# A change to a kernel

A Trainium2 kernel in raw Bass. Each change is traced through the code before it is run; then its result is given, and at the end why.

## The inputs

From the reference program:

~~~python
D_MODEL = 1024
BATCH = 1
SEQ = 512
DEPTH = 1
MIX_WIDTH = D_MODEL
DIFF_WIDTH = MIX_WIDTH // 2
RET_WIDTH = MIX_WIDTH - DIFF_WIDTH
N_DIFF_HEADS = 4
DIFF_V_DIM = DIFF_WIDTH // N_DIFF_HEADS
DIFF_QK_DIM = DIFF_V_DIM // 2
N_RET_HEADS = 4
RET_V_DIM = RET_WIDTH // N_RET_HEADS
RET_QK_DIM = RET_V_DIM // 2
DIFF_QK_COLS = N_DIFF_HEADS * 2 * DIFF_QK_DIM
RET_QK_COLS = N_RET_HEADS * RET_QK_DIM
SPLIT_SIZES = (DIFF_QK_COLS, DIFF_QK_COLS, DIFF_WIDTH, RET_QK_COLS, RET_QK_COLS, RET_WIDTH, RET_WIDTH)
SPLIT_POINTS = (512, 1024, 1536, 1792, 2048, 2560)
IN_COLS = 3072
ROPE_THETA = 500000.0
ROPE_FRACTION = 4
RET_THETA = 10000.0
Q_BLOCK = 128
RET_CHUNK = 128
N_KEYS = 128
N_EXPERTS = N_KEYS * N_KEYS
PEER_HEADS = 8
PEER_TOPK = 16
PEER_KEY_DIM = 256
PEER_TOKEN_BLOCK = 128
EPS = 1e-6
CONV_W = D_MODEL
CONV_K = 3
M_HEADS = 8
M_V = D_MODEL
M_DV = M_V // M_HEADS
M_DK = M_DV // 2
M_QK = M_HEADS * M_DK
QK_CONV_K = 4
CHUNK = 64
P_HEADS = 8
P_TOPK = 16
P_DQ = 256
def setup_inputs(seed=0):
    out = dict(first_inputs(seed))
    for name, value in second_inputs(seed + 1).items():
        if name != "x":
            out[name + "_2"] = value
    return out
def setup_inputs(seed=0):
    import zlib
    import numpy as np
    out = dict(_drawn_inputs(seed))
    spreads = {}
    factors = {'diff_lambda': 3.338,
     'norm1_pre_2': 3.222,
     'norm1_post_2': 4.41,
     'b_igate_2': 64.0,
     'mh_norm_w_2': 6.051,
     'norm2_post_2': 8.0}
    for name, (base, spread) in spreads.items():
        noise = np.random.default_rng([zlib.crc32(name.encode()), seed]).standard_normal(out[name].shape)
        drawn = base * np.exp(spread * noise) if base else spread * noise
        out[name] = __import__('jax').numpy.asarray(drawn.astype(out[name].dtype))
    for name, factor in factors.items():
        out[name] = (out[name] * factor).astype(out[name].dtype)
    return out
~~~

## The kernel

This version passes the check below. Parts that the changes do not touch are left out, as marked.

~~~python
import itertools
from contextlib import ExitStack
import numpy as np
import concourse.bass as bass
from concourse import mybir
F32 = mybir.dt.float32
BF16 = mybir.dt.bfloat16
U32 = mybir.dt.uint32
ALU = mybir.AluOpType
ACT = mybir.ActivationFunctionType
AX = mybir.AxisListType.X
P = 128
D = 1024
T = 512
TB = T // P
DC = D // P
# ... lines 17 to 23 left out
NK = 128
# ... lines 25 to 27 left out
SLAB = DC * 512
HALF = SLAB // 2
GB = 2
RING = 6
# ... lines 32 to 35 left out
DT = (TB - GB) * P
TILES = NK
BODY = 4
CK = 32
CHUNKS = NK // CK
STEPS = CK // BODY
# ... lines 42 to 46 left out
TURN = 16
# ... lines 48 to 50 left out
assert 2 * FIRST_PAIR[CHUNKS] == RING * UNITS and SGROUPS == BODY * STEPS
# ... lines 52 to 58 left out
N_IN1, N_OUT1, N_WQ, N_Z, N_ADA, N_CONV, N_QK, N_V, N_O, N_BR, N_OUT2 = 6, 2, 4, CK // 4, 12, 6, 2, 2, 2, 8, 2
N_EXP = TILES // 2 - N_Z
LATE = CK - 4 * ROUNDS
# ... lines 62 to 66 left out
S_EXP1 = S_WQ1 + N_WQ + N_Z
S_CONV = S_EXP1 + N_EXP
S_QK2 = S_CONV + N_CONV
# ... lines 70 to 73 left out
S_WQ2 = S_OUT2 + N_OUT2
S_EXP2 = S_WQ2 + N_WQ + N_Z
N_SLABS = S_EXP2 + N_EXP
def pair_dots_at(tile):
    c, t = divmod(tile, CK)
    if tile < 0:
        return []
    return [FIRST_PAIR[c] + q for q in range(PASS_PAIRS[c]) if q * CK // PASS_PAIRS[c] == t]
# ... lines 82 to 96 left out
def build(nc, d, out):
    with ExitStack() as ctx:
# ... lines 99 to 104 left out
        x_res = sb("x_res", [P, TB, D])
        xn = sb("xn", [P, TB, D])
        hT = sb("hT", [P, DC, T])
        wring = sb("wring", [P, PAIR, SLAB])
        NRING, NSPREAD = RING * 2 * D, 2 * DT * CK
# ... lines 110 to 113 left out
        zeros = sb("zeros", [1, P + 512], BF16)
# ... lines 115 to 129 left out
        proj = ps("proj", [P, 4, 512])
# ... lines 131 to 134 left out
        rows = part(ring, 0, NRING).rearrange("p (r n) -> p r n", r=RING)
# ... lines 136 to 138 left out
        act_z = hT[:, 0:2, 0:DT]
        coef_t = hT[:, 2:4, 0:DT]
        first_coefs = hT[:, 0:4, 0:DT]
        first_z = part(ring, NRING + NSPREAD // 2, CK * DT).rearrange("p (i t) -> p i t", t=DT)
        hot1 = hT[:, 4:4 + PARTS, 0:TG * CK].bitcast(BF16).rearrange("p c (k t n u) -> p c k t n u", k=2, n=CK, u=2)
        onehot1 = hT[:, 7, 0:TG * CK].bitcast(BF16).rearrange("p (k t n u) -> p k t n u", k=2, n=CK, u=2)
        rest = hT[:, 7, 0:DT]
# ... lines 146 to 160 left out
        gain2 = part(ring, 26624, D)
# ... lines 162 to 198 left out
        late = part(ring, NRING, 2 * D).rearrange("p (k n) -> p k n", k=2)
        mod1 = part(ring, NRING + 2 * D, 2 * D).rearrange("p (k n) -> p k n", k=2)
        scaled = part(ring, NRING + 4 * D, TB * D).rearrange("p (b n) -> p b n", b=TB)
        early = part(ring, NRING + 8 * D, GB * D).rearrange("p (b n) -> p b n", b=GB)
        mod2 = part(ring, 24576, 3 * D).rearrange("p (k n) -> p k n", k=3)
# ... lines 204 to 225 left out
        mhg = part(work, 4096, D)
        post = part(work, 4096, 2 * D).rearrange("p (k n) -> p k n", k=2)
# ... lines 228 to 257 left out
        sq_done, b_arg, z_ready = sem("sq_done"), sem("b_arg"), sem("z_ready")
# ... lines 259 to 263 left out
        mm_done, mm_free = sem("mm_done"), sem("mm_free")
# ... lines 265 to 279 left out
        slot_free, acc_done, acc_free = sem("slot_free"), sem("acc_done"), sem("acc_free")
# ... lines 281 to 292 left out
        ada_dram = nc.dram_tensor("ada_rows", (1, 6 * D), F32).ap()
        def peer_sum(tb):
            return gathered[:, tb, :].rearrange("p (k n) -> p k n", k=2) if tb < GB else proj[:, 2 * (tb - GB):2 * (tb - GB) + 2, :]
# ... lines 296 to 305 left out
        def conv_at(job):
            return obk[:, job - 4, :] if job in (4, 5) else proj[:, job % 4, :]
        def out_row(tb):
            return hT[:, 2 * tb:2 * tb + 2, :]
# ... lines 310 to 316 left out
        TR_T1 = TR_F1 + 8
        TR_N2 = TR_T1 + 2
        TR_YM = TR_N2 + 8
        TR_F2 = TR_YM + 8
        TR_T2 = TR_F2 + 8
        @block.sync
        def _(sp):
            def quarter(q):
                return wring[:, q // 2, q % 2 * HALF:(q % 2 + 1) * HALF]
            for n, (a, b) in enumerate(XT_LOADS):
                sp.dma_start(hT[:, a:b, :], d["xT"][:, a:b, :]).then_inc(in_xT[n], 16)
                if n < 2:
                    sp.dma_start(quarter(0)[:, 512 * a:512 * b], d["slabs"][0, :, 512 * a:512 * b]).then_inc(slab_head[n], 16)
                elif n == 2:
                    sp.dma_start(quarter(0)[:, 512 * a:512 * b], d["slabs"][0, :, 512 * a:512 * b]).then_inc(slab[0], 16)
                else:
                    sp.dma_start(quarter(1), d["slabs"][1]).then_inc(slab[1], 16)
            for tb in range(TB):
                sp.dma_start(x_res[:, tb, :], d["x"][tb * P:(tb + 1) * P, :]).then_inc(in_x[tb], 16)
            for q in (2, 3):
                sp.dma_start(quarter(q), d["slabs"][q]).then_inc(slab[q], 16)
            def reload(first, n, whole):
                with sp.Fori(0, n // PAIR) as it:
                    pair = it + first // PAIR
                    for q in range(2 * PAIR):
                        sp.wait_ge(mm_done, pair * 8 + (4 * (q // 2) + 4 if whole else 2 * q + 2))
                        sp.dma_start(quarter(q), d["slabs"][bass.ds(pair * 4 + (q + 4), 1)].rearrange("s p n -> (s p) n")).then_inc(slab[q], 16)
            reload(S_IN1, N_IN1, True)
            reload(S_ADA, N_ADA, False)
            reload(S_OUT1, N_OUT1, True)
# ... lines 347 to 354 stand in the diff
                sp.wait_ge(out_ready, n + 1)
                sp.dma_start(out[tb * P:(tb + 1) * P, :], x_res[:, tb, :]).then_inc(stored, 16)
            sp.wait_ge(stored, 16 * TB)
        @block.gpsimd
        def _(pool):
            flat = eid[:, :, :].rearrange("p s b -> p (s b)")
            def gather_row(layer, k, r):
                pool.sem_inc(paced, 1)
                pool.indirect_dma_start(
                    rows[:, r, :], None, d[f"experts{layer + 1}"],
                    bass.IndirectOffsetOnAxis(idx[:, k, r:r + 1], 0)).then_inc(row[r], 16)
            def gather_first(layer):
                pool.wait_ge(eid_first, layer + 1)
                pool.tensor_copy(idx[:, 0, 0:GROUP], flat[:, 0:GROUP]).then_inc(idx_first, 1)
# ... lines 369 to 372 left out
            def gather(layer):
# ... lines 374 to 383 left out
                with pool.Fori(0, UNITS // 2 - 1) as it:
                    for k in range(2):
                        unit(it * 2 + (k + 2), k, RING)
# ... lines 387 to 416 left out
        def _(pe):
# ... lines 418 to 434 left out
            def token_major(first, n, lhs):
                with pe.Fori(0, n // PAIR) as it:
                    pair = it + first // PAIR
# ... lines 438 to 440 left out
            def token_block(pair, k, tb, lhs, job):
# ... lines 442 to 444 left out
                for c in range(DC):
                    if tb == 0 and c == DC // 2:
                        half_landed(2 * k + 1, pair)
                    m = pe.matmul(proj[:, job % 4, :], lhs[:, c, tb * P:(tb + 1) * P],
                                  wring[:, k, c * 512:(c + 1) * 512], start=(c == 0), stop=(c == DC - 1))
                m.then_inc(mm_done, 1)
            def transposed_tile(k, j, rhs):
                for c in range(DC):
                    at = (j * DC + c) * P
                    m = pe.matmul(proj[:, j, :], wring[:, k, at:at + P], rhs[:, c, :],
                                  start=(c == 0), stop=(c == DC - 1))
                m.then_inc(mm_done, 1)
            def all_read(first):
                pe.wait_ge(mm_free, 4 * first + 4)
            def transposed_slab(k, pair, rhs=hT):
# ... lines 460 to 464 left out
            def transposed(first, n, rhs):
                with pe.Fori(0, n // PAIR) as it:
                    for k in range(PAIR):
                        transposed_slab(k, it + first // PAIR, rhs)
# ... lines 469 to 472 left out
            for c in range(DC):
# ... lines 474 to 476 left out
                elif c == 2:
                    half_landed(0, S_IN1)
                elif c == DC // 2:
                    half_landed(1, S_IN1)
                for tb in range(TB):
                    m = pe.matmul(proj[:, tb, :], hT[:, c, tb * P:(tb + 1) * P], wring[:, 0, c * 512:(c + 1) * 512],
                                  start=(c == 0), stop=(c == DC - 1))
                    if c == DC - 1:
                        m.then_inc(mm_done, 1)
            pe.wait_ge(in_ident, 16)
            for s in range(1, N_IN1):
                for tb in range(TB):
                    token_block(S_IN1 + s // PAIR, s % PAIR, tb, hT, 4 * (s % PAIR) + tb)
# ... lines 490 to 494 left out
            def modulation(rows):
                for n in rows:
                    pair, k = divmod(S_ADA + n, PAIR)
                    for half in range(2):
# ... lines 499 to 503 left out
                        m.then_inc(mm_done, 2)
            def scores(n):
# ... lines 506 to 510 left out
                for m in range(2):
                    q = slice(QK * m, QK * m + QK)
                    s = pe.matmul(proj[:, 2 * (n % 2) + m, :], dqT[q, h, tb * P:(tb + 1) * P], dkT[q, h, :],
# ... lines 514 to 539 left out
            def ret_scores(h):
                q = slice(QK * (h % 2), QK * (h % 2) + QK)
                for j in range(TB):
                    if h:
                        pe.wait_ge(rp_ready, TB * (h - 1) + j + 1)
                    pe.matmul(proj[:, j, :], rqkT[q, 2 + h // 2, j * P:(j + 1) * P], rqkT[q, h // 2, :],
# ... lines 546 to 564 left out
            def out_half(half, tb):
                pe.wait_ge(tr_free, TR_MIX + half * TB + tb + 1)
                for c in range(4 * half, 4 * half + 4):
                    m = pe.matmul(proj[:, tb, :], hT[:, c, tb * P:(tb + 1) * P], wring[:, 0, c * 512:(c + 1) * 512],
                                  start=(c == 0), stop=(c == DC - 1))
                if half:
                    m.then_inc(mm_done, 1)
# ... lines 572 to 592 left out
            for n in range(TB, N_OUT1 * TB):
                token_block(S_OUT1 // PAIR, n // TB, n % TB, hT, n)
# ... lines 595 to 598 left out
            def route(layer, first, job, norm):
                half_landed(2 * first % 4, 2 * first // 4)
                for blocks in (range(TB - 1), range(TB - 1, TB)):
# ... lines 602 to 605 left out
                    for m in range(2):
                        bank_free(4 * first + m)
                        for c in range(DC):
                            w = (m * DC + c) * P
                            i = pe.matmul(proj[:, m, at], wring[:, 0, w:w + P], hT[:, c, at], start=(c == 0), stop=(c == DC - 1))
                        if blocks[0]:
                            i.then_inc(mm_done, 1)
# ... lines 613 to 623 left out
                for h in range(1, PH):
                    half = 2 * first + head_half(h)
                    half_landed(half % 4, half // 4)
                    for m in range(2):
                        bank_free(2 * half + m)
                        transposed_tile(half % 4 // 2, 2 * (half % 2) + m, hT)
                        if m:
                            key_scores(2 * h)
                        elif h % 2:
                            key_scores(2 * h - 1)
                    if h % 2:
                        more_tiles(first, h - 1, h)
                        key_scores(2 * h + 1)
                        more_tiles(first, h, h + 1)
            def expert_tile(k, j, of=range(DC)):
                for c in of:
                    at = j * D + c * P
                    m = pe.matmul(proj[:, j, 0:DT], wring[:, k, at:at + P], hT[:, c, GB * P:T],
                                  start=(c == 0), stop=(c == DC - 1))
                if c == DC - 1:
                    m.then_inc(mm_done, 1)
            def more_tiles(first, a, b):
                for t in range(a, b):
                    n = 4 * first + tile_job(t)
                    if t % 2 == 0:
# ... lines 649 to 659 stand in the diff
                pe.wait_ge(spread_free, grp + 1)
                for t in range(TG):
                    for c in range(PARTS):
                        m = pe.matmul(tps[:, k, t * CK:(t + 1) * CK], paired2[:, k, t // 2, :, t % 2] if t < pairs else hot2[:, k, t, :],
                                      hot1[:, c, k, t // 2, :, t % 2],
                                      start=(c == 0), stop=(c == PARTS - 1))
                m.then_inc(spread_done, 1)
            def choices(layer, job):
                pe.wait_ge(key_free, layer * HP + HP + 4)
                pe.wait_ge(choice_set, layer + 1)
                for b in range(TB - GB):
                    transposes(job + b, [choice[:, GB + b, c, :] for c in range(3)])
            def experts(layer, first, job):
                pe.wait_ge(tr_free, job + 2)
# ... lines 674 to 676 left out
                    if half == 0:
                        if t % 2 == 0:
                            half_landed(n // 2 % 4, n // 8)
                        bank_free(n)
                    expert_tile(n // 4 % 2, n % 4, range(4 * half, 4 * half + 4))
                    spread_group(g + layer * CHUNKS * SGROUPS, g % 2, ON_DVE)
                def spread_step(it, c, j):
                    if c < CHUNKS:
                        n = it * BODY + j
                        spread_group(n + (layer * CHUNKS + c) * SGROUPS, j % 2)
                def dots_tile(tile, j):
                    k, at = j // 2, (j % 2) * HALF
                    pe.wait_ge(z_act, tile + (layer * (TILES - CK) - CK - 1 + 4))
                    for c in range(DC):
# ... lines 691 to 706 stand in the diff
                            if j % 2 == 0:
                                half_landed(2 * k + j // 2, it + first // PAIR)
                            sum_tile(it * PAIR * BODY + (k * BODY + j), first_coefs[:, j, :], k, j * D, 1)
                            spread_step(it * PAIR + k, 1, j)
                half_landed(0, (first + CK // BODY) // PAIR)
                dots_tile(CK, 0)
                for c in range(1, CHUNKS):
                    def step(it, last):
                        pair = it + (first + CK // BODY) // PAIR + (c - 1) * STEPS
                        for j in range(BODY):
                            if j < BODY - 1:
                                half_landed(j + 1, pair)
                            elif not last:
                                half_landed(0, pair + 1)
# ... lines 721 to 733 stand in the diff
            more_tiles(S_WQ1, LATE - 1, LATE)
            experts(0, S_EXP1, TR_T1)
            all_read(S_CONV)
            for n in range(2):
                half_landed(n, S_CONV // PAIR)
            for n, blocks in enumerate((ENDS[:GB], ENDS[GB:])):
                at = slice(blocks[0] * P, (blocks[-1] + 1) * P)
                for tb in blocks:
                    job = ENDS.index(tb)
                    pe.wait_ge(xn_ready, TB + job + 1)
                    for k in range(2):
                        transposes(TR_N2 + 2 * job + k, [opened_at(tb)[:, (4 * k + c) * P:(4 * k + c + 1) * P] for c in range(4)])
                pe.wait_ge(tr_free, TR_N2 + 4 * n + 4)
                for j in range(6):
                    if j == 4 and n == 0:
                        half_landed(2, S_CONV // PAIR)
                    for c in range(DC):
                        w = (j % 4 * DC + c) * P
                        m = pe.matmul(conv_at(j)[:, at], wring[:, j // 4, w:w + P], hT[:, c, at], start=(c == 0), stop=(c == DC - 1))
                    if n:
                        m.then_inc(mm_done, 1)
            half_landed(3, S_CONV // PAIR)
            for j in (2, 3):
                bank_free(4 * S_CONV + 4 + j)
                transposed_tile(1, j, hT)
            transposed(S_CONV + PAIR, N_CONV - PAIR, hT)
            pe.wait_ge(in_lstm, 16 * 4)
            for g in range(2):
                for c in range(DC):
                    m = pe.matmul(obk[0:MH, g, :], wif[:, c, g * MH:(g + 1) * MH], hT[:, c, :],
# ... lines 764 to 766 left out
            transposed(S_QK2, N_QK, hT)
# ... lines 768 to 776 left out
            def lstm_scores(h):
                q = slice(QK * (h % 2), QK * (h % 2) + QK)
                for s in range(TB):
                    if h:
                        pe.wait_ge(p_ready, TB * (h - 1) + s + 1)
                    pe.matmul(proj[:, s, s * P:T], kT2[q, h // 2, s * P:(s + 1) * P], qT2[q, h // 2, s * P:T],
# ... lines 783 to 794 left out
            for k in range(N_V):
                for tb in range(TB):
                    token_block(S_V2 // PAIR, k, tb, hT, 4 * k + tb)
# ... lines 798 to 803 left out
            def output_half(n):
# ... lines 805 to 808 left out
                for c in range(4 * half, 4 * half + 4):
                    m = pe.matmul(tps[:, 1, :], hT[:, c, tb * P:(tb + 1) * P], wring[:, 0, c * 512:(c + 1) * 512],
                                  start=(c == 0), stop=(c == DC - 1))
                if half:
                    m.then_inc(mm_done, 1)
# ... lines 814 to 824 left out
            for tb in range(TB):
                token_block(S_O2 // PAIR, 1, tb, hT, 4 + tb)
            for tb in range(TB):
                ym_transposes(0, tb)
            def branch_tile(pair, k, j):
# ... lines 830 to 832 left out
                transposed_tile(k, j, (hT, yaT, hT, ymT)[j])
# ... lines 834 to 841 left out
            with pe.Fori(1, N_BR // PAIR) as it:
                for k in range(PAIR):
                    for j in range(4):
                        branch_tile(it + S_BR // PAIR, k, j)
# ... lines 846 to 852 left out
            route(1, S_WQ2, TR_F2, 2)
            more_tiles(S_WQ2, PH, LATE - 1)
            choices(1, TR_T2)
            more_tiles(S_WQ2, LATE - 1, LATE)
            experts(1, S_EXP2, TR_T2)
        @block.scalar
        def _(act):
            steps = Count(act, act_s)
            act.dma_start(gcol, d["attn_norm_g"]).then_inc(in_g1, 16)
            act.dma_start(ident[:, :], d["ident"]).then_inc(in_ident, 16)
            act.dma_start(iota, d["iota"]).then_inc(in_cst, 16)
            def root(dst, src, n, done):
                act.activation(dst, src, ACT.Sqrt, bias=epsc, scale=1.0 / n).then_inc(done, 1)
            def rms(tb, src):
                dst = xn[:, tb, :]
                steps.inc(act.activation(dst if len(src.shape) == 2 else dst.rearrange("p (k n) -> p k n", k=2), src, ACT.Square,
                                         accum_out=ss[:, tb:tb + 1]))
                steps.wait()
# ... lines 871 to 877 stand in the diff
                    act.wait_ge(z_ready, z)
                return act.activation(junk(k), halved((scaled if k else x_res)[:, tb, :]), ACT.Square, scale=D ** -0.5,
                                      accum_out=meanq[:, k, tb:tb + 1])
            def both_roots(at, n):
                act.wait_ge(b_arg, n)
                act.activation(roots[:, 0, at], meanq[:, 0, at], ACT.Sqrt, bias=epsc)
                act.activation(roots[:, 1, at], bothq[:, at], ACT.Sqrt, bias=epsc2).then_inc(rms_done, 1)
            def turned(job, n, dst):
                for j in range(n):
                    act.wait_ge(tr_done, job + j + 1)
                    act.activation(dst(j), tps[:, (job + j) % 2, :].rearrange("p (c t) -> p c t", c=4),
                                   ACT.Copy).then_inc(tr_free, 1)
            def block_turned(job, n, tb):
                turned(job + 2 * n, 2, lambda j: hT[:, 4 * j:4 * j + 4, tb * P:(tb + 1) * P])
            def norm_turned(job, t):
                turned(job, 2 * TB, lambda j: t[:, 4 * (j % 2):4 * (j % 2) + 4, (j // 2) * P:(j // 2 + 1) * P])
            def take(s, tb, dst, func):
                act.wait_ge(mm_done, 4 * s + tb + 1)
                act.activation(dst, proj[:, tb, :], func, scale=rstd[:, tb:tb + 1]).then_inc(mm_free, 1)
# ... lines 897 to 932 left out
            def exps(n):
# ... lines 934 to 936 left out
                for m in range(2):
                    e = act.activation(prob[:, n % 2, m, :], proj[:, 2 * (n % 2) + m, :], ACT.Exp,
# ... lines 939 to 969 left out
            act.wait_ge(mm_done, 4 * S_OUT1)
            act.activation(ada_parts, obk[:, 1, :].rearrange("p (k n) -> p k n", k=2), ACT.Copy).then_inc(mm_free, 4 * N_ADA)
            turned(TR_MIX, 2 * TB, lambda j: hT[:, 4 * (j // TB):4 * (j // TB) + 4, (j % TB) * P:(j % TB + 1) * P])
# ... lines 973 to 976 left out
            def route(layer, first, func):
                for h in range(PH):
                    for m in range(2):
                        g, n = 2 * h + m, 4 * first + 2 * head_half(h) + m
                        act.wait_ge(mm_done, n + 1)
                        act.wait_ge(key_done, layer * HP + g + 1)
                        act.activation(qT[:, g % 4, :], proj[:, n % 4, :], ACT.Copy).then_inc(mm_free, 1)
                    if h % 2:
                        more_gelus(first, h - 1, h + 1, func)
            def more_gelus(first, a, b, func):
                for t in range(a, b):
                    n = 4 * first + tile_job(t)
                    act.wait_ge(mm_done, n + 1)
                    act.activation(first_z[:, t, :], proj[:, n % 4, 0:DT], func).then_inc(mm_free, 1)
# ... lines 991 to 997 left out
            def spread_take(layer, c, g, k, token):
                act.wait_ge(spread_done, g + ((layer * CHUNKS + c) * SGROUPS + 1 + 2))
                act.activation(spread[:, c % 2, bass.ds(token, TG), :], tps[:, k, 0:TG * CK].rearrange("p (t n) -> p t n", t=TG),
# ... lines 1001 to 1010 left out
            def tile_gelu(layer, tile, j, func):
                act.wait_ge(z_done, tile + (layer * (TILES - CK) + 1 - CK))
                act.wait_ge(coef_t_ready, tile + (layer * TILES + 1))
                act.activation(act_z[:, j % 2, :], obk[:, j % 2, 0:DT], func).then_inc(z_act, 1)
            def ada(first, n):
                return ada_dram[0:1, first * D:(first + n) * D].to_broadcast([P, n * D])
            def experts(layer, first, job, func, dense_squares):
# ... lines 1018 to 1027 left out
                def spread_round(it, opening):
                    for g in range(RGROUPS):
                        n = it * RGROUPS + g
                        token = it * (RGROUPS * TG) + g * TG
# ... lines 1032 to 1036 left out
                        if g % 2 == 0 and (g or not opening):
                            t = LATE + 4 * it + g // 2 - 1
                            more_gelus(first, t, t + 1, func)
                        if g % 4 == 1:
                            row_gelu(layer, (it + ROUTED) * RING + g // 4 * GROUP, GROUP, func)
                for it in range(ROUNDS):
                    spread_round(it, it == 0)
                more_gelus(first, CK - 1, CK, func)
                spread_take(layer, 0, SGROUPS - 1, (SGROUPS - 1) % 2, DT - TG)
                for c in range(CHUNKS):
                    if c + 1 < CHUNKS:
                        hot2_group(layer, c + 1, 0, 0, 0, range(TG))
                    if c:
                        act.wait_ge(coef_t_ready, layer * TILES + c * CK + 2)
                    if c == 1:
                        act.wait_ge(mm_done, 4 * first + CK - 2)
                    if c + 1 == CHUNKS:
                        late_loads(layer)
                    for tile in range(CK):
                        it, j = divmod(tile, TURN)
                        if c:
                            tile_gelu(layer, tile + c * CK, j, func)
                        if c + 1 < CHUNKS and tile:
                            taken(layer, c, tile - 1)
                        if c + 1 < CHUNKS and tile + 1 < CK:
                            hot2_group(layer, c + 1, tile + 1, (tile + 1) % 2, (tile + 1) * TG, range(TG))
                        for m in pair_dots_at(c * CK + tile):
                            row_gelu(layer, 2 * m, 2, func)
                    if c + 1 < CHUNKS:
                        taken(layer, c, CK - 1)
                dense_squares()
                row_gelu(layer, UNITS * RING, TAIL, func)
            def taken(layer, c, tile):
                if c == 0:
                    act.wait_ge(coef_t_ready, tile + (layer * TILES + 1 + 2))
# ... lines 1072 to 1080 left out
            for tb in range(TB):
# ... lines 1082 to 1085 left out
                elif tb == 2:
# ... lines 1087 to 1091 left out
            def sum_ready(tb):
                if tb < GB:
                    act.wait_ge(acc_free, tb + 1)
                else:
                    act.wait_ge(mm_free, 4 * S_EXP1 + 4 * N_EXP // (TB - GB) * (tb - GB + 1) + 4)
# ... lines 1097 to 1111 left out
            experts(0, S_WQ1, TR_T1, ACT.Gelu, sums_squared)
# ... lines 1113 to 1118 left out
            for j in range(DC):
                job = 4 * S_CONV + 3 * j
                act.wait_ge(mm_done, job + 1)
# ... lines 1122 to 1137 left out
            for j in range(N_QK * 4):
                act.wait_ge(mm_done, 4 * S_QK2 + j + 1)
                if j >= 2:
                    act.wait_ge(qk_conv, j)
                act.activation(cx[:, j % 2, 3:3 + T], proj[:, j % 4, :], ACT.Copy).then_inc(mm_free, 1)
# ... lines 1143 to 1152 left out
            for s in range(N_V):
                for tb in range(TB):
                    act.wait_ge(mm_done, 4 * (S_V2 + s) + tb + 1)
                    act.activation(vaug[:, tb, 4 * s:4 * s + 4, 0:P], proj[:, tb, :].rearrange("p (h n) -> p h n", h=4),
# ... lines 1157 to 1159 left out
            def output_taken(tb):
                act.wait_ge(mm_done, 4 * S_O2 + tb + 1)
# ... lines 1162 to 1175 left out
            for n in range(TB, N_O * TB):
                act.wait_ge(mm_done, 4 * S_O2 + n + 1)
                act.activation(sig[:, n % 4, :], proj[:, n % 4, :], ACT.Sigmoid).then_inc(mm_free, 1)
            turned(TR_YM, 2 * TB, lambda j: ymT[:, 4 * (j // TB):4 * (j // TB) + 4, (j % TB) * P:(j % TB + 1) * P])
            for n in range(2 * DC):
                act.wait_ge(mm_done, 4 * S_BR + 2 * n + 1)
                if n >= 4:
                    act.wait_ge(mixT_ready, (n - 4) // 2 + 1)
                act.activation(sig[:, n % 4, :], proj[:, (2 * n) % 4, :], ACT.Sigmoid).then_inc(g_sig, 1)
            act.wait_ge(mixT_ready, DC)
            for k, n in enumerate(("norm1_post_2", "norm2_pre_2")):
                act.dma_start(post[:, k, :], d[n]).then_inc(in_post, 16)
            act.dma_start(subk, d["keys2"]).then_inc(in_keys, 16)
            for tb in range(TB):
                act.wait_ge(mm_done, 4 * S_OUT2 + 2 * tb + 2)
                rms(tb, proj[:, 2 * (tb % 2):2 * (tb % 2) + 2, :])
                if tb:
                    block_turned(TR_F2, tb - 1, tb - 1)
                act.wait_ge(x_ready, TB + tb + 1)
                rms(tb, x_res[:, tb, :])
# ... lines 1196 to 1203 stand in the diff
            for tb in range(GB, TB):
                root(rstd[:, tb:tb + 1], ss[:, tb:tb + 1], D, rms_done)
            act.wait_ge(slot_free, 2 * GB * SLOTS + RING)
            for tb in range(GB):
                steps.inc(act.activation(out_row(tb), peer_sum(tb), ACT.Square, accum_out=ss[:, tb:tb + 1]))
                steps.wait()
                root(rstd[:, tb:tb + 1], ss[:, tb:tb + 1], D, rms_done)
        @block.vector
        def _(v):
            steps = Count(v, vec)
            def link(ins):
                steps.inc(ins)
                steps.wait()
            def bcast(t, axis, shape):
# ... lines 1218 to 1220 left out
            for k, (s, n) in enumerate(((mm_free, 4), (key_done, 4), (key_free, 4), (slot_free, RING), (spread_done, 2),
                                        (spread_free, 2), (z_act, 4), (coef_t_ready, 2))):
                v.memset(zeros[:, 80 * k:80 * (k + 1)], 0.0).then_inc(s, n)
# ... lines 1224 to 1232 left out
            for n, (a, b) in enumerate(XT_LOADS):
                v.wait_ge(in_xT[n], 16)
                for c in range(a, b):
                    v.tensor_scalar(hT[:, c, :], hT[:, c, :], gcol[:, c:c + 1], None, ALU.mult).then_inc(xT_ready, 1)
# ... lines 1237 to 1276 left out
            def maxima(n):
# ... lines 1278 to 1280 left out
                link(v.tensor_reduce(mx[:, n % 2, :], proj[:, 2 * (n % 2):2 * (n % 2) + 2, :], AX, ALU.max))
# ... lines 1282 to 1327 left out
            for h in range(H):
# ... lines 1329 to 1331 left out
                for j in range(TB):
                    v.wait_ge(rs_done, TB * h + j + 1)
                    at = (TB - 1 - j) * P
                    v.scalar_tensor_tensor(rP[:, h % 2, j, :], proj[:, j, :], QK ** -0.5, decay[:, h, at:at + T],
# ... lines 1336 to 1347 left out
            for s in range(N_OUT1):
                for tb in range(TB):
                    v.wait_ge(mm_done, 4 * (S_OUT1 + s) + tb + 1)
                    c = slice(512 * s, 512 * (s + 1))
                    v.tensor_tensor(x_res[:, tb, c], x_res[:, tb, c], proj[:, tb, :], ALU.add).then_inc(mm_free, 1)
# ... lines 1353 to 1445 left out
            def row_dots(layer, rows_of):
                for n in rows_of:
                    r = n % RING
                    v.wait_ge(row[r], 16 * (layer * (UNITS + (r < TAIL)) + n // RING + 1))
                    v.scalar_tensor_tensor(rows[:, r, 0:D], rows[:, r, 0:D], 1.0, xn[:, r % GB, :], ALU.mult, ALU.mult,
# ... lines 1451 to 1456 left out
            def row_sums(layer, done, rows_of):
                v.wait_ge(coef_done, layer * COEFS + done + 1)
                for n in rows_of:
                    r = n % RING
                    v.wait_ge(slot_free, layer * GB * SLOTS + n - 1 + RING)
                    v.scalar_tensor_tensor(gathered[:, r % GB, :], rows[:, r, D:2 * D], coef[:, r:r + 1], gathered[:, r % GB, :],
# ... lines 1463 to 1476 left out
            def hot_group(layer, c, g, k, token, pair, both=False):
# ... lines 1478 to 1480 left out
                v.tensor_tensor(onehot1[:, k, :, :, :], bcast(iota2[:, c * CK:(c + 1) * CK, :], 1, [P, TG // 2, CK, 2]),
                                bcast(keys[:, 0, tok].rearrange("p (t u) -> p t u", u=2), 2, [P, TG // 2, CK, 2]),
# ... lines 1483 to 1485 left out
                    v.tensor_tensor(paired2[:, k, 0:ON_DVE // 2, :, :], bcast(iota2[:, :, :], 1, some),
                                    bcast(keys[:, 1, bass.ds(token, ON_DVE)].rearrange("p (t u) -> p t u", u=2), 2, some), ALU.is_equal)
                v.wait_ge(hot1_set, g + (first + 1))
                box = [P, TG // 2, PARTS, CK, 2]
                v.tensor_tensor(hot1[:, :, k, :, :, :].rearrange("p c t n u -> p t c n u"), bcast(onehot1[:, k, :, :, :], 2, box),
                                bcast(parts[:, pair, :, :], 3, box), ALU.mult).then_inc(hot_ready, 1)
            def first_pass_coefs(layer, first, tile, j):
                v.wait_ge(mm_done, tile + (4 * first - 3))
                v.tensor_tensor(first_coefs[:, j % 4, :], first_z[:, bass.ds(tile, 1), :].rearrange("p i t -> p (i t)"),
                                spread[:, 0, :, bass.ds(tile, 1)].rearrange("p t n -> p (t n)"), ALU.mult).then_inc(coef_t_ready, 1)
            def tile_coefs(layer, first, c, key, j):
                tile = key + c * CK
                v.wait_ge(z_act, tile + (layer * (TILES - CK) - CK + 1 + 4))
                v.wait_ge(mm_done, tile * 2 + (4 * first - CK - 2))
# ... lines 1500 to 1506 stand in the diff
                    rank_keys(layer, 2 * h)
                    rank_keys(layer, 2 * h + 1)
                    choose(layer, h)
                    if h == 1:
                        numbers(slice(0, K)).then_inc(eid_first, 1)
                chosen(layer)
                v.wait_ge(tr_free, job + 2)
                gate_parts(job)
                for it in range(ROUNDS):
                    for g in range(RGROUPS):
                        hot_group(layer, 0, it * RGROUPS + g, g % 2, it * (RGROUPS * TG) + g * TG, it * (RGROUPS * TG // 2) + g * TG // 2, True)
                        u, h = it + ROUTED, g // 4
                        if g % 4 == 0:
                            row_dots(layer, half_rows(u, h, 0, 2))
                        elif g % 4 == 1:
                            row_dots(layer, half_rows(u, h, 2, GROUP))
                        elif g % 4 == 2:
# ... lines 1524 to 1527 left out
                for c in range(CHUNKS):
                    v.wait_ge(spread_free, (layer * CHUNKS + c + 1) * SGROUPS + 2)
                    if c == 0:
                        v.wait_ge(mm_free, 4 * first + 4)
                    if c == 1:
                        v.wait_ge(mm_done, 4 * first + CK - 1)
                    if c == 0:
                        for j in range(LEAD):
                            first_pass_coefs(layer, first, j, j)
                    def turn(it, last):
                        for j in range(TURN):
                            tile = it * TURN + j
                            if c + 1 < CHUNKS:
                                hot_group(layer, c + 1, tile, j % 2, it * (TURN * TG) + j * TG, it * (TURN * TG // 2) + j * TG // 2)
                            if c:
# ... lines 1543 to 1548 stand in the diff
                                row_sums(layer, done, pair_rows(m))
                            for m in pair_dots_at(c * CK + tile):
# ... lines 1551 to 1563 stand in the diff
                    i.then_inc(acc_free, 1)
                else:
                    i.then_inc(mm_free, 4 * N_EXP // (TB - GB))
            def gained(tb):
                if tb < GB:
                    v.wait_ge(acc_free, tb + 1)
                else:
                    v.wait_ge(mm_free, 4 * S_EXP1 + 4 * N_EXP // (TB - GB) * (tb - GB + 1) + 4)
                v.tensor_tensor(scaled[:, tb, :], x_res[:, tb, :], late[:, 0, :], ALU.mult).then_inc(z_ready, 1)
            def both(at, n):
                v.wait_ge(sq_done, n)
                v.scalar_tensor_tensor(bothq[:, at], meanq[:, 0, at], EPS, meanq[:, 1, at], ALU.mult, ALU.add).then_inc(b_arg, 1)
            def unscaled(tb):
                return v.tensor_tensor(opened_at(tb), x_res[:, tb, :], late[:, 1, :], ALU.mult)
            def opened(tb, n):
                at = slice(tb, tb + 1)
                v.wait_ge(rms_done, RMS_N2 + n)
                link(v.reciprocal(roots[:, :, at], roots[:, :, at]))
                v.scalar_tensor_tensor(opened_at(tb), opened_at(tb), roots[:, 1, at], mod1[:, 0, :],
                                       ALU.mult, ALU.add).then_inc(xn_ready, 1)
            def pair_opened(n, blocks):
                a, b = blocks
                summed(a)
                gained(a)
                summed(b)
                unscaled(a)
                both(slice(a, a + 1), n + 1)
                gained(b)
                opened(a, n + 1)
# ... lines 1593 to 1609 stand in the diff
            v.wait_ge(x_ready, TB)
            link(v.memset(cx[:, :, 0:2], 0.0))
            v.wait_ge(in_conv, 16)
            for j in range(DC):
                job, k = 4 * S_CONV + 3 * j, j % 2
                v.wait_ge(c_copied, j + 1)
                v.wait_ge(mm_done, job + 2)
                v.tensor_tensor(cx[:, k, 2:2 + T], csb[:, k, :], conv_at(3 * j + 1), ALU.mult).then_inc(mm_free, 2)
                v.wait_ge(mm_free, job + 2 + 4)
                link(v.tensor_scalar(ctmp[:, k, :], cx[:, k, 0:T], convw[:, 3 * j:3 * j + 1], None, ALU.mult))
                for t in (1, 2):
                    link(v.scalar_tensor_tensor(ctmp[:, k, :], cx[:, k, t:t + T], convw[:, 3 * j + t:3 * j + t + 1],
                                                ctmp[:, k, :], ALU.mult, ALU.add))
                v.wait_ge(mm_done, job + 3)
                v.tensor_tensor(yaT[:, j, :], ctmp[:, k, :], conv_at(3 * j + 2), ALU.mult).then_inc(mm_free, 1)
# ... lines 1625 to 1661 left out
            def weighted(n):
# ... lines 1663 to 1668 left out
                link(v.scalar_tensor_tensor(mP[:, h % 2, at:at + T - s * P], proj[:, s, s * P:T], QK ** -0.5,
# ... lines 1670 to 1697 left out
            link(v.tensor_tensor(hmw, hmw, bcast(mhg, 1, [P, TB, D]), ALU.mult))
# ... lines 1699 to 1706 left out
            for n in range(2 * DC):
                j, m = divmod(n, 2)
                v.wait_ge(g_sig, n + 1)
                v.wait_ge(mm_done, 4 * S_BR + 2 * n + 2)
                if n >= 4:
                    v.wait_ge(mixT_ready, (n - 4) // 2 + 1)
                v.tensor_tensor(sig[:, n % 4, :] if m else br1[:, j % 2, :], sig[:, n % 4, :], proj[:, (2 * n + 1) % 4, :],
# ... lines 1714 to 1716 left out
                    v.tensor_tensor(mixT[:, j, :], br1[:, j % 2, :], sig[:, n % 4, :], ALU.add).then_inc(mixT_ready, 1)
            v.wait_ge(in_post, 16 * 2)
            v.wait_ge(in_mod2, 16)
            v.tensor_tensor(mod2[:, 0, :], mod2[:, 0, :], post[:, 0, :], ALU.mult)
            link(v.scalar_tensor_tensor(mod2[:, 2, :], mod2[:, 2, :], 1.0, post[:, 1, :], ALU.add, ALU.mult))
            for tb in range(TB):
                inverse_rms(RMS_F2 + 2 * tb + 1, tb)
                v.scalar_tensor_tensor(hmw[:, tb, :].rearrange("p (k n) -> p k n", k=2), proj[:, 2 * (tb % 2):2 * (tb % 2) + 2, :],
                                       rstd[:, tb:tb + 1], mod2[:, 0, :].rearrange("p (k n) -> p k n", k=2),
                                       ALU.mult, ALU.mult).then_inc(mm_free, 2)
                v.wait_ge(mm_free, 4 * S_OUT2 + 2 * tb + 2 + 4)
                v.tensor_tensor(x_res[:, tb, :], x_res[:, tb, :], hmw[:, tb, :], ALU.add).then_inc(x_ready, 1)
                inverse_rms(RMS_F2 + 2 * tb + 2, tb)
                modulated(tb, tb, x_res, rstd[:, tb:tb + 1], mod2[:, 2, :], mod2[:, 1, :])
# ... lines 1731 to 1737 stand in the diff
                                            late[:, 0, :].rearrange("p (k n) -> p k n", k=2), ALU.mult, ALU.mult))
                x = x_res[:, tb, :].rearrange("p (k n) -> p k n", k=2)
                v.tensor_tensor(x, x, out_row(tb), ALU.add).then_inc(out_ready, 1)
def by_rows(w):
    return w.reshape(DC, P, -1, 512).transpose(2, 1, 0, 3).reshape(-1, P, SLAB)
def by_tiles(tiles):
    t = np.stack(tiles).reshape(-1, 4, DC, P, P)
    return t.transpose(0, 3, 1, 2, 4).reshape(-1, P, SLAB)
def by_experts(u, v):
    ut = u.reshape(NK, NK, DC, P).transpose(0, 3, 2, 1).reshape(NK, P, D)
    v = v.reshape(NK, NK, D)
    def slabs(t):
        n = SLAB // t.shape[2]
        return t.reshape(-1, n, P, t.shape[2]).transpose(0, 2, 1, 3).reshape(-1, P, SLAB)
    return [slabs(ut[:CK]), np.concatenate([slabs(v[:CK]), slabs(np.concatenate([ut, v], axis=2)[CK:])])]
def queries_and_tiles(wq, first):
# ... lines 1754 to 1759 left out
    return np.stack(order).reshape(-1, 2, P, HALF).transpose(0, 2, 1, 3).reshape(-1, P, SLAB)
def halves(slabs):
    return slabs.reshape(-1, P, 2, HALF).transpose(0, 2, 1, 3).reshape(-1, P, HALF)
# ... lines 1763 to 1766 left out
def constants():
# ... lines 1768 to 1776 left out
    sel = np.zeros((MH, MH, P), np.float32)
# ... lines 1778 to 1820 left out
def kernel(**inputs):
# ... lines 1822 to 1826 left out
    out = nc.dram_tensor("out", (T, D), F32, kind="ExternalOutput").ap()
    build(nc, d, out)
    got = run_bass_kernel_spmd(nc, [{f"in_{n}": t for n, t in arrays.items()}], core_ids=[0])
    return got.results[0]["out"].reshape(1, T, D)
~~~

## The check

Each version is built for the chip and then run in the instruction-level simulator with its race detector on. The run must end, and the outputs must be finite and agree with the reference within bounds. A version can fail by a data race, a semaphore race, a deadlock, NaN or inf, wrong values, a read of memory that it has not written, or a refusal by the build. The simulator fills memory that was never written with NaN and refuses most reads of bytes that still belong to an earlier tile.

## Change 1, to the kernel above

~~~diff
--- before.py
+++ after.py
@@ -347,8 +347,8 @@
             reload(S_WQ1, N_WQ + N_Z + N_EXP + N_CONV + N_QK, False)
             reload(S_V2, N_V + N_O, True)
             reload(S_BR, N_BR, False)
-            sp.wait_ge(mm_done, 4 * S_WQ2)
             for q in range(2 * PAIR):
+                sp.wait_ge(mm_done, 4 * S_WQ2 - 1 + q // 2)
                 sp.dma_start(quarter(q), d["slabs"][2 * S_WQ2 + q]).then_inc(slab[q], 16)
             reload(S_WQ2, N_WQ + N_Z + N_EXP - PAIR, False)
             for n, tb in enumerate(ENDS):
@@ -649,11 +649,9 @@
                         half_landed(n // 2 % 4, n // 8)
                     bank_free(n)
                     expert_tile(n // 4 % 2, n % 4)
-            def clear_sum(start):
+            def clear_sum():
                 for c in range(2 * (TB - GB)):
-                    z = pe.matmul(proj[:, c, :], zeros[0:1, 0:P], zeros[0:1, P:P + 512], start=start,
-                                  stop=not start, skip_group_check=True)
-                return z
+                    pe.matmul(proj[:, c, :], zeros[0:1, 0:P], zeros[0:1, P:P + 512], start=True, stop=False, skip_group_check=True)
             def spread_group(grp, k, pairs=0):
                 pe.wait_ge(hot_ready, grp + 1)
                 pe.wait_ge(hot2_ready, grp + 1)
@@ -691,16 +689,18 @@
                         m = pe.matmul(obk[:, j % 2, 0:DT], wring[:, k, at + c * P:at + (c + 1) * P], hT[:, c, GB * P:T],
                                       start=(c == 0), stop=(c == DC - 1))
                     m.then_inc(z_done, 1)
-                def sum_tile(tile, coefs, k, at, jobs):
+                def sum_tile(tile, coefs, k, at, jobs, ends=False):
                     pe.wait_ge(coef_t_ready, tile + (layer * TILES + 1 + 2))
                     for b in range(TB - GB):
                         for c in range(2):
                             m = pe.matmul(proj[:, 2 * b + c, :], coefs[:, b * P:(b + 1) * P],
                                           wring[:, k, at + c * 512:at + (c + 1) * 512],
-                                          start=False, stop=False, skip_group_check=True)
+                                          start=False, stop=ends, skip_group_check=True)
+                        if ends and b == 0:
+                            m.then_inc(acc_done, 1)
                     m.then_inc(mm_done, jobs)
                 all_read(first)
-                clear_sum(True)
+                clear_sum()
                 with pe.Fori(0, STEPS // PAIR) as it:
                     for k in range(PAIR):
                         for j in range(BODY):
@@ -721,13 +721,13 @@
                             if j < BODY - 1 or not last:
                                 dots_tile(it * BODY + (c * CK + j + 1), (j + 1) % BODY)
                             spread_step(it, c + 1, j)
-                            sum_tile(it * BODY + (c * CK + j), coef_t[:, j % 2, :], j // 2, j % 2 * HALF + D, 2)
+                            sum_tile(it * BODY + (c * CK + j), coef_t[:, j % 2, :], j // 2, j % 2 * HALF + D, 2,
+                                     last and j + 1 == BODY)
                     ends = c + 1 == CHUNKS
                     with pe.Fori(0, STEPS - ends) as it:
                         step(it, False)
                     if ends:
                         step(STEPS - 1, True)
-                clear_sum(False).then_inc(acc_done, 1)
             route(0, S_WQ1, TR_F1, 0)
             more_tiles(S_WQ1, PH, LATE - 1)
             choices(0, TR_T1)
@@ -871,7 +871,7 @@
                 root(rstd[:, tb:tb + 1], ss[:, tb:tb + 1], D, rms_done)
             def both_squares(tb, z, k):
                 def junk(k):
-                    return hT[:, 4 * (tb - GB) + 2 * k:4 * (tb - GB) + 2 * k + 2, :] if tb >= GB else halved(rows[:, tb, k * D:(k + 1) * D])
+                    return hT[:, 4 * k + 2 * (tb - GB):4 * k + 2 * (tb - GB) + 2, :] if tb >= GB else halved(rows[:, tb, k * D:(k + 1) * D])
                 def halved(t):
                     return t.rearrange("p (k n) -> p k n", k=2)
                 if k:
@@ -1196,8 +1196,11 @@
             block_turned(TR_F2, TB - 1, TB - 1)
             route(1, S_WQ2, ACT.Gelu_apprx_tanh)
             def outputs_squared():
-                act.wait_ge(acc_done, 2)
                 for tb in range(GB, TB):
+                    if tb == GB:
+                        act.wait_ge(acc_done, 2)
+                    else:
+                        act.wait_ge(mm_done, 4 * N_SLABS)
                     steps.inc(act.activation(out_row(tb), peer_sum(tb), ACT.Square, accum_out=ss[:, tb:tb + 1]))
                 steps.wait()
             experts(1, S_WQ2, TR_T2, ACT.Gelu_apprx_tanh, outputs_squared)
@@ -1500,7 +1503,7 @@
                 v.tensor_tensor(coef_t[:, j % 2, :], act_z[:, j % 2, :],
                                 spread[:, c % 2, :, bass.ds(key, 1)].rearrange("p t n -> p (t n)"),
                                 ALU.mult).then_inc(coef_t_ready, 1)
-            def experts(layer, first, job, dense):
+            def experts(layer, first, job, gains, dense):
                 v.wait_ge(tr_free, job)
                 link(v.memset(gathered, 0.0))
                 for h in range(PH):
@@ -1543,6 +1546,8 @@
                                 tile_coefs(layer, first, c, tile, j)
                             elif not last or j + LEAD < TURN:
                                 first_pass_coefs(layer, first, tile + LEAD, j + LEAD)
+                            if c * CK + tile == TILES - 2 * BODY:
+                                gains()
                             for m in pair_sums_at(c * CK + tile):
                                 done = HALVES + m - FIRST_PAIR[0]
                                 row_coefs(layer, done, 2 * m, 2)
@@ -1551,13 +1556,18 @@
                                 row_dots(layer, pair_rows(m))
                     for it in range(CK // TURN):
                         turn(it, it + 1 == CK // TURN)
-                dense()
+                if dense:
+                    dense()
                 tail = range(UNITS * RING, UNITS * RING + TAIL)
                 row_dots(layer, tail)
                 row_coefs(layer, COEFS - 1, tail[0], TAIL)
                 row_sums(layer, COEFS - 1, tail)
                 v.wait_ge(slot_free, (layer + 1) * GB * SLOTS + RING)
             def summed(tb):
+                if tb == GB:
+                    v.wait_ge(acc_done, 1)
+                elif tb > GB:
+                    v.wait_ge(mm_done, 4 * S_CONV)
                 x = x_res[:, tb, :].rearrange("p (k n) -> p k n", k=2)
                 i = v.tensor_tensor(x, x, peer_sum(tb), ALU.add)
                 if tb < GB:
@@ -1593,17 +1603,17 @@
                 both(slice(b, b + 1), n + 2)
                 link(unscaled(b))
                 opened(b, n + 2)
-            def dense():
+            def modulation_gains():
                 v.wait_ge(in_late, 32)
                 v.wait_ge(in_mod1, 16)
                 link(v.scalar_tensor_tensor(mod1[:, 1, :], mod1[:, 1, :], 1.0, late[:, 1, :], ALU.add, ALU.mult))
                 link(v.tensor_tensor(late[:, 1, :], mod1[:, 1, :], late[:, 0, :], ALU.mult))
-                v.wait_ge(acc_done, 1)
+            def dense():
                 pair_opened(0, range(GB, TB))
             def modulated(place, tb, src, inverse, scale, shift):
                 link(v.scalar_tensor_tensor(xn[:, place, :], src[:, tb, :], inverse, scale, ALU.mult, ALU.mult))
                 v.tensor_tensor(xn[:, place, :], xn[:, place, :], shift, ALU.add).then_inc(xn_ready, 1)
-            experts(0, S_EXP1, TR_T1, dense)
+            experts(0, S_EXP1, TR_T1, modulation_gains, dense)
             pair_opened(TB - GB, range(GB))
             for tb in range(TB):
                 v.tensor_scalar(x_res[:, tb, :], scaled[:, tb, :], roots[:, 0, tb:tb + 1], None, ALU.mult).then_inc(x_ready, 1)
@@ -1731,7 +1741,7 @@
             def gained_last():
                 v.wait_ge(in_last, 16 * 2)
                 link(v.tensor_tensor(late[:, 0, :], late[:, 0, :], late[:, 1, :], ALU.mult))
-            experts(1, S_EXP2, TR_T2, gained_last)
+            experts(1, S_EXP2, TR_T2, gained_last, None)
             for n, tb in enumerate(ENDS):
                 inverse_rms(RMS_END + n + 1, tb)
                 link(v.scalar_tensor_tensor(out_row(tb), peer_sum(tb), rstd[:, tb:tb + 1],
~~~

### Trace

1. Hunks in order.
- SP: the wait before the four S_WQ2 quarter loads moves into the loop, at `4 * S_WQ2 - 1 + q // 2`. It touches `wring`, `slab[q]` and `mm_done`.
- PE `clear_sum`: only the opening form remains (banks 0 to 3 of `proj`, from `zeros`).
- PE `sum_tile`: gains `ends`, which sets `stop` and increments `acc_done` after b = 0.
- PE call site: passes `last and j + 1 == BODY`. The closing `clear_sum(False).then_inc(acc_done, 1)` goes.
- ACT `both_squares`: new `hT` scratch planes for tb of 2 and 3.
- ACT `outputs_squared`: `acc_done` 2 for tb 2, `mm_done` 4*N_SLABS for tb 3.
- DVE `experts`: takes `gains`, called at tile TILES - 2*BODY, and an optional `dense`.
- DVE `summed`: waits `acc_done` 1 for tb 2 and `mm_done` 4*S_CONV for tb 3.
- DVE `dense`: splits off `modulation_gains`. Layer 1 passes `gained_last` as gains and None as dense.

2. SP loads. q = 0 and 1 cover `wring[:, 0]` and need 4*S_WQ2 - 1. q = 2 and 3 cover `wring[:, 1]` and need 4*S_WQ2. N_OUT2 is 2, so the preceding slabs give 8 jobs. Is job 7 of 8 the last reader of `wring[:, 0]`? The PE loop for OUT2 is left out. ACT waits `4 * S_OUT2 + 2 * tb + 2` and reads `proj[:, 2 * (tb % 2):2 * (tb % 2) + 2, :]`, so each row block makes two jobs, one per slab. `token_block` reads `wring[:, k]` into bank `job % 4`. With bank 2*(tb%2)+k holding column half k, the eighth job is tb 3, k 1. The count S_OUT2*4+7 then means that tb 3, k 0 is complete, since matmuls complete in program order. The printed consumers fit this; the issue order of k inside a block is not printed.

3. Do the `mm_done` numbers at the end of the experts match the new waits? The first pass has 32 tiles with one job each, and the other 96 tiles carry two, so 32 + 192 = 224 = 4*N_EXP with N_EXP = 64 - 8 = 56. The existing wait `tile * 2 + (4 * first - CK - 2)` for tile 127 gives 4*first + 220. That is the count after tile 125: 32 + 94*2 = 220. The last tile therefore brings 4*(first + 56), which is 4*S_CONV in layer 0 and 4*N_SLABS in layer 1. Both new waits are reachable, and by PE increments alone. The last one rides on the b = 1, c = 1 matmul, after every other.

4. Groups. `clear_sum()` opens all four banks with start=True over [P, 512]. Every `sum_tile` matmul writes the same full banks with start=False. On the last tile all four (b, c) matmuls carry stop=True. `last` is True only in `step(STEPS - 1, True)`, with c = 3 and j = 3; the Fori trips pass a literal False. So each bank closes once, and no value is lost, because the removed matmuls added zero. On the chip `last_mm` acts like 0x0, as the PSUM page of the Trainium skill says. `acc_done` rises once a layer: 1, then 2.

5. The early release of b = 0. DVE `summed(2)` waits `acc_done` 1 and reads `peer_sum(2)`, which is banks 0 and 1. PE may then still be writing `proj[:, 2 * b + c]` with b = 1, banks 2 and 3. The banks differ, so there is no collision. `summed(3)` reads banks 2 and 3 only after `mm_done` 4*S_CONV. In layer 1 ACT reads the same split under `acc_done` 2 and `mm_done` 4*N_SLABS.

6. Does the early `mm_free` increment of 112 from `summed(2)` release something wrongly? PE's next such wait is `all_read(S_CONV)` at 4*S_CONV + 4, that is 4*S_EXP1 + 224 + 4, which needs both increments. ACT's `sum_ready(2)` needs 4*S_EXP1 + 116, met by the first increment alone. No other increment of `mm_free` falls in that window in the printed code.

7. Scratch in `hT`. After `summed(2)`, the PE's last b = 1 matmuls may still be reading `coef_t[:, 1, :]`, which is `hT[:, 3, 0:DT]`. What does ACT write for tb 2? With k = 0 the new expression gives planes 0 and 1, and with k = 1 planes 4 and 5; plane 3 is avoided. The old form would have used planes 2 and 3 for k = 1. For tb 3, k = 0 takes planes 2 and 3 and k = 1 takes 6 and 7. Both come after `sum_ready(3)`, hence after `summed(3)`, hence after the final `mm_done`.

8. Other readers of planes 0, 1, 4 and 5. `act_z` (planes 0 and 1) is read by DVE `tile_coefs`, earlier on the queue than `summed(2)`. The last one's result fed the PE matmuls that DVE waited for. The `hT[:, c, GB * P:T]` operands belong to `dots_tile`, whose last issue precedes the last `sum_tile`. `hot1` (from plane 4) is read by spread groups, and no later chunk is spread at c = 3. PE completion order plus `acc_done`, then the DVE increment of `mm_free`, carries all of this to ACT.

9. Layer 1 scratch. `out_row(2)` is planes 4 and 5 and `out_row(3)` is 6 and 7. The first is written while PE can still read plane 3, which is disjoint. The roots for both follow `steps.wait()`, so the DVE readers of `out_row` come later through `rms_done`.

10. The position of `gains()`. `for it in range(CK // TURN)` is a Python loop, so the comparison is between plain numbers. 120 = 3*32 + 24 is met at c = 3, it = 1, j = 8, exactly once.

11. Bytes touched by the gains. `late` and `mod1` occupy `ring` from NRING to NRING + 4096 elements. NSPREAD = 2*256*32 = 16384, so `spread[:, 0]` spans NRING to NRING + 8192 and `spread[:, 1]` the rest. At c = 3 coefficients come from `spread[:, c % 2]`, the second half. The first half had its last use at c = 2, and ACT waits `coef_t_ready` for that whole chunk (96 + 2) before `late_loads(layer)`. Gains inside chunk 3 overwrite nothing live. `scaled[:, 2]` also sits in the first half, and PE never reads `spread`.

12. Can `gains()` hang? It waits `in_late`, `in_mod1` or `in_last` at tile 120. ACT calls `late_loads(layer)` at c = 3 before its tile loop, needing only chunk 2's coefficients from DVE, which precede tile 120. The body of `late_loads` is left out, so whether it holds every one of these loads, `in_last` included, is not shown. Its layer argument and its place after the release of that half fit it. If it does, there is no cycle.

13. Data order in `modulation_gains`. The first `link` waits its own completion before `late[:, 1, :]` is rewritten from `mod1[:, 1, :]`, and the second is linked too. The reader, `unscaled`, comes after on DVE. All operands are SBUF on 128 partitions. The static step count suits `link`.

14. Names. `dense` None is guarded by `if dense`. `summed`, `pair_opened` and `modulation_gains` are defined before `experts(0, ...)` is called. `summed(0)` and `summed(1)` take no new wait, as before, since their sums are in `gathered`.

15. Weighing. No fault follows from the printed lines. The riskiest new access is ACT's scratch write for tb 2 while PE finishes b = 1, and `4 * k + 2 * (tb - GB)` closes it by keeping off plane 3. The remaining doubt is in unprinted places: the OUT2 issue order and the loads inside `late_loads`. The forecast is that the version passes.

Verdict before the run: it passes the check (chance of passing: 88 in 100).

### Result

The version passed the check.

## Why change 1 passed

A near version failed with a data race:

~~~text
RaceCondition: Single-core race (core 0)
WRITE(hT) without proper synchronization with prior op READ(hT) which is PE instruction #5532, but this WRITE is only synchronized with PE instructions through #5530.
Prior Instruction I-4263 :  PE Matmult out=[dt.float32@proj_set+1536:[[2048, 128], [1, 512]]] in=[dt.float32@wring_set+7680:[[8192, 128], [1, 512]], dt.float32@hT_set+1664:[[4096, 128], [1, 128]]] start_tensor_calc=False stop_tensor_calc=True tile_size=(128, 128) tile_position=(0, 0)  update:S[mm_done]+=2
[cut]
~~~

From that version to this one:

~~~diff
--- before.py
+++ after.py
@@ -872,5 +872,5 @@
             def both_squares(tb, z, k):
                 def junk(k):
-                    return hT[:, 4 * (tb - GB) + 2 * k:4 * (tb - GB) + 2 * k + 2, :] if tb >= GB else halved(rows[:, tb, k * D:(k + 1) * D])
+                    return hT[:, 4 * k + 2 * (tb - GB):4 * k + 2 * (tb - GB) + 2, :] if tb >= GB else halved(rows[:, tb, k * D:(k + 1) * D])
                 def halved(t):
                     return t.rearrange("p (k n) -> p k n", k=2)
~~~

The risky place is the early release of the first half of the dense sum. With `if ends and b == 0`, `acc_done` rises before the two b = 1 matmuls of the last tile. Those still read `coef_t[:, 1, :]`, which is `hT[:, 3, 0:DT]`.

DVE runs `summed(a)`, then `gained(a)`, and only then `summed(b)` with its wait on `4 * S_CONV`. So ACT's squares for tb 2 are ordered behind b = 0 only. The new `junk` gives tb 2 the planes 0 and 1 (k = 0) and 4 and 5 (k = 1), clear of plane 3. Plane 3 goes to tb 3, whose sum waits for the final `mm_done`.

The near version keeps `4 * (tb - GB) + 2 * k`, so tb 2, k = 1 writes planes 2 and 3. The message names the reader: `hT_set+1664` is 3 * 512 + 128, plane 3 from column 128, the b = 1 coefficients. `proj_set+1536` is bank 3, so this is b = 1, c = 1, the last matmul, #5532. Order reached only #5530, which is likely b = 0, c = 1, the one that raises `acc_done`. The writer is not named, but the two versions differ only in `junk`, and of its old planes only those of tb 2, k = 1 include plane 3, so the writer is that square.

The rule comes from the message: a write must be ordered after every earlier read of its bytes. Before the change `acc_done` followed all the sums, so the old planes were safe.

The trace in hindsight. The forecast was right. Step 7 decided it: it asked what ACT writes while b = 1 is still read, placed `coef_t[:, 1, :]` in plane 3, and saw that the old form would have used planes 2 and 3. That is the near version's fault. Recounted, 32 + 192 = 224, 32 + 94 * 2 = 220, 4*S_EXP1 + 116 and tile 120 = 3 * 32 + 24 all hold. 

Step 2 rested on the left-out OUT2 loop and step 12 on the left-out body of `late_loads`. The pass settles both for the simulator: the earlier reload raced with nothing, and the gains at tile 120 did not hang. No chip run is shown.

To carry over. When a completion signal is moved ahead of the last matmuls of a sum, list the operands those matmuls still read, and check that everything released by the signal, scratch outputs of squares included, writes none of them.
